# A change to a kernel

A Trainium2 kernel in Tile. Each change is traced through the code before it is run; then its result is given, and at the end why.

## The inputs

From the reference program:

~~~python
D_MODEL = 1024
BATCH = 1
SEQ = 256
DEPTH = 2
MEM_LEN = 256
HEAD_DIM = 64
SELF_WIDTH = 3 * D_MODEL // 4
N_MOBA_HEADS = SELF_WIDTH // HEAD_DIM
N_DIFF_HEADS = SELF_WIDTH // (2 * HEAD_DIM)
N_MEM_HEADS = 4
MEM_WIDTH = N_MEM_HEADS * HEAD_DIM
A_IN = 3 * SELF_WIDTH + MEM_WIDTH
B_IN = SELF_WIDTH + MEM_WIDTH
D_FF = 4 * D_MODEL
MOBA_BLOCK = 256
MOBA_TOPK = 3
Q_BLOCK = 128
MOBA_Q_CHUNK = 32
ROPE_THETA = 10000.0
EPS = 1e-6
NEG = -1e30
N_A_LAYERS = DEPTH // 2
N_B_LAYERS = DEPTH - N_A_LAYERS
kernel_name = "yoco_diffattn_moba_hybrid"
_drawn_inputs = setup_inputs
def setup_inputs(seed: int = 0) -> dict:
    key = jax.random.key(seed)
    ks = iter(jax.random.split(key, 40))
    def nrm(shape, scale):
        return jax.random.normal(next(ks), shape, jnp.float32) * scale
    def gain(shape):
        return 1.0 + nrm(shape, 0.02)
    NA, NBL, D = N_A_LAYERS, N_B_LAYERS, D_MODEL
    return {
        "x": nrm((BATCH, SEQ, D), 1.0),
        "mem": nrm((BATCH, MEM_LEN, D), 1.0),
        "a_norm_attn": gain((NA, D)),
        "a_w_in": nrm((NA, D, A_IN), D ** -0.5),
        "a_lambda": nrm((NA, 4, HEAD_DIM), 0.1),
        "a_subln": gain((NA, 2 * HEAD_DIM)),
        "a_mem_norm": gain((NA, D)),
        "a_w_mem_kv": nrm((NA, D, 2 * MEM_WIDTH), D ** -0.5),
        "a_w_out": nrm((NA, D, D), D ** -0.5),
        "a_norm_mlp": gain((NA, D)),
        "a_w_up": nrm((NA, D, D_FF), D ** -0.5),
        "a_w_down": nrm((NA, D_FF, D), D_FF ** -0.5),
        "kv_norm": gain((D,)),
        "w_kv": nrm((D, 2 * SELF_WIDTH), D ** -0.5),
        "b_norm_attn": gain((NBL, D)),
        "b_w_in": nrm((NBL, D, B_IN), D ** -0.5),
        "b_mem_norm": gain((NBL, D)),
        "b_w_mem_kv": nrm((NBL, D, 2 * MEM_WIDTH), D ** -0.5),
        "b_w_out": nrm((NBL, D, D), D ** -0.5),
        "b_norm_mlp": gain((NBL, D)),
        "b_w_up": nrm((NBL, D, D_FF), D ** -0.5),
        "b_w_down": nrm((NBL, D_FF, D), D_FF ** -0.5),
        "final_norm": gain((D,)),
    }
def setup_inputs(seed=0):
    import zlib
    import numpy as np
    out = dict(_drawn_inputs(seed))
    spreads = {}
    factors = {'a_lambda': 6.217,
     'a_subln': 3.739,
     'a_mem_norm': 8.0,
     'a_norm_mlp': 3.319,
     'kv_norm': 8.0,
     'b_norm_attn': 8.0,
     'b_mem_norm': 8.0,
     'b_norm_mlp': 13.358,
     'final_norm': 7.987}
    for name, (base, spread) in spreads.items():
        noise = np.random.default_rng([zlib.crc32(name.encode()), seed]).standard_normal(out[name].shape)
        drawn = base * np.exp(spread * noise) if base else spread * noise
        out[name] = __import__('jax').numpy.asarray(drawn.astype(out[name].dtype))
    for name, factor in factors.items():
        out[name] = (out[name] * factor).astype(out[name].dtype)
    return out
~~~

## The kernel

This version passes the check below.

~~~python
import math
from contextlib import ExitStack
import concourse.bass as bass
import concourse.tile as tile
from concourse import mybir
from concourse._compat import with_exitstack
F32 = mybir.dt.float32
F32R = mybir.dt.float32r
BF = mybir.dt.bfloat16
I32 = mybir.dt.int32
AF = mybir.ActivationFunctionType
OP = mybir.AluOpType
AX = mybir.AxisListType
D, S, FF = 1024, 256, 4096
KT = D // 128
EPS = 1e-6
LAM0 = 0.8 - 0.6 * math.exp(0.0)
GAINS = ("a_norm_attn", "a_mem_norm", "a_norm_mlp", "kv_norm", "b_norm_attn", "b_mem_norm",
         "b_norm_mlp", "final_norm")
NCHUNK = 192
CW = 1024
NW = 8
@with_exitstack
def tile_hybrid(ctx: ExitStack, tc: tile.TileContext, xt, memt, wall, gains, subln, lam, trig, out):
    nc = tc.nc
    const = ctx.enter_context(tc.tile_pool(name="const", bufs=1))
    wts = ctx.enter_context(tc.tile_pool(name="wts", bufs=1))
    work = ctx.enter_context(tc.tile_pool(name="work", bufs=1))
    psum = ctx.enter_context(tc.tile_pool(name="psum", bufs=1, space=bass.MemoryType.PSUM))
    pools = {}
    def acc(name):
        return psum.tile([128, 512], F32, name=name, tag="acc", bufs=4)
    def tps(name):
        return psum.tile([128, 512], F32, name=name, tag="tps", bufs=2)
    def sps(name):
        return psum.tile([128, 512], F32, name=name, tag="sps", bufs=2)
    def atile(shape, name, tag, bufs, dt=F32):
        return pools["a"].tile(shape, dt, name=name, tag=tag, bufs=bufs)
    state = {"i": 0}
    def chunk(pieces=1, dma_pieces=1):
        i = state["i"]
        state["i"] += 1
        w = wts.tile([128, CW], F32, name="w", tag="w", bufs=4)
        h = wts.tile([128, CW], F32R, name="wh", tag="wh", bufs=NW)
        l = wts.tile([128, CW], F32R, name="wl", tag="wl", bufs=NW)
        n = CW // dma_pieces
        for p in range(dma_pieces):
            nc.sync.dma_start(w[:, p * n:(p + 1) * n], wall[i][:, p * n:(p + 1) * n])
        n = CW // pieces
        for p in range(pieces):
            s = slice(p * n, (p + 1) * n)
            nc.scalar.copy(h[:, s], w[:, s])
            nc.vector.tensor_sub(l[:, s], w[:, s], h[:, s].bitcast(F32))
        return h, l
    def split_scaled(src, gain, h, l):
        nc.scalar.activation(h, src, AF.Copy, scale=gain)
        nc.vector.scalar_tensor_tensor(l, src, gain, h.bitcast(F32), op0=OP.mult, op1=OP.subtract)
    def split_pair(name, tag, pool):
        ts = [pool.tile([128, KT, S], F32R, name=name + c, tag=tag + c, bufs=1) for c in "hl"]
        return [[t[:, k] for k in range(KT)] for t in ts]
    def split_norm(src, gname, name, tag, pool):
        h, l = split_pair(name, tag, pool)
        for k in range(KT):
            split_scaled(src[:, k], g[gname][:, k:k + 1], h[k], l[k])
        return h, l
    def mem_split(gname, st, first=False):
        hs, ls = [], []
        for a in range(2):
            w = wts.tile([128, 4, S], F32, name="mw", tag="w", bufs=4)
            h = wts.tile([128, 4, S], F32R, name="mh", tag="wh", bufs=NW)
            l = wts.tile([128, 4, S], F32R, name="ml", tag="wl", bufs=NW)
            if first and a == 0:
                nc.sync.dma_start(w[:, 0:2], memt[:, 0:2])
                yield
                nc.sync.dma_start(w[:, 2:4], memt[:, 2:4])
            else:
                nc.sync.dma_start(w, memt[:, 4 * a:4 * a + 4])
            for i in range(4):
                k = 4 * a + i
                split_scaled(w[:, i], g[gname][:, k:k + 1], h[:, i], l[:, i])
                hs.append(h[:, i])
                ls.append(l[:, i])
            for i in range(4):
                if st is not None:
                    st.add(w[:, i])
            yield
        yield hs, ls
    def rsqrt(ms, n, name):
        y = work.tile([128, n], F32, name=name, tag="rs_y", bufs=8)
        t = work.tile([128, n], F32, name=name + "t", tag="rs_t", bufs=4)
        q = work.tile([128, n], F32, name=name + "q", tag="rs_q", bufs=4)
        nc.vector.tensor_scalar(y.bitcast(I32), ms.bitcast(I32), -0.5, float(0x5F3759DF), op0=OP.mult, op1=OP.add)
        nc.vector.tensor_mul(t, y, y)
        nc.vector.tensor_mul(t, t, ms)
        nc.vector.scalar_tensor_tensor(q, t, -10.0 / 3.0, t, op0=OP.add, op1=OP.mult)
        nc.vector.scalar_tensor_tensor(y, q, 5.0, y, op0=OP.add, op1=OP.mult)
        nc.vector.scalar_tensor_tensor(t, y, -0.5 * 0.375 ** 2, y, op0=OP.mult, op1=OP.mult)
        nc.vector.tensor_mul(t, t, ms)
        nc.vector.tensor_scalar(t, t, 0.375, 1.5 * 0.375, op0=OP.mult, op1=OP.add)
        nc.vector.tensor_mul(y, y, t)
        return y
    class Stats:
        def __init__(self, name, early=KT):
            self.name, self.n, self.early, self.ps = name, 0, early, None
            self.acc = work.tile([128, S], F32, name=name + "acc", tag="sqa", bufs=2)
        def add(self, src):
            self.n += 1
            if self.n == 1:
                nc.scalar.activation(self.acc, src, AF.Square)
                return
            sq = work.tile([128, S], F32, name="sq", tag="sq", bufs=3)
            nc.scalar.activation(sq, src, AF.Square)
            if self.n > self.early:
                self.mm(sq, False, self.n == KT)
                return
            nc.gpsimd.tensor_tensor(self.acc, self.acc, sq, op=OP.add)
            if self.n == self.early and self.early < KT:
                self.mm(self.acc, True, False)
        def mm(self, src, start, stop):
            if self.ps is None:
                self.ps = tps(self.name + "_ss")
            for h in range(2):
                nc.tensor.matmul(self.ps[:, h:h + 1], src[:, h * 128:(h + 1) * 128], ones[:, 0:1],
                                 start=start and h == 0, stop=stop, skip_group_check=True)
        def rstd(self, pool=None):
            if self.early == KT:
                self.mm(self.acc, True, True)
            ms = work.tile([128, 2], F32, name=self.name + "_ms", tag="ms", bufs=4)
            nc.vector.tensor_scalar(ms, self.ps[:, 0:2], 1.0 / D, EPS, op0=OP.mult, op1=OP.add)
            return rsqrt(ms, 2, self.name)
    def stats(src, name):
        st = Stats(name)
        for k in range(KT):
            st.add(src[:, k])
        return st.rstd()
    def bcast(col, name):
        ps = tps(name + "_bc")
        for h in range(2):
            dg = work.tile([128, 128], F32, name="dg", tag="dg", bufs=2)
            nc.vector.tensor_scalar_mul(dg, ident, col[:, h:h + 1])
            nc.tensor.matmul(ps[:, h * 128:(h + 1) * 128], ones, dg, start=True, stop=True)
        o = work.tile([128, S], F32, name=name, tag="bc", bufs=1)
        nc.vector.tensor_copy(o, ps[:, 0:S])
        return o
    def nat_block(parts, ch=None):
        if ch is None:
            ch = [chunk() for _ in range(4)]
        pss = [acc("nat"), acc("nat")]
        for xh, xl, c0, c1 in parts:
            for k in range(KT):
                wh, wl = ch[k // 2]
                o = (k % 2) * 512
                for hf in range(2):
                    ts = slice(hf * 128, (hf + 1) * 128)
                    for i, (a, b) in enumerate(((xh, wh), (xl, wh), (xh, wl))):
                        nc.tensor.matmul(pss[hf][:, c0:c1], a[k][:, ts], b[:, o + c0:o + c1],
                                         start=(k == 0 and i == 0), stop=(k == KT - 1 and i == 2))
        return pss
    def evac(ps, hf, r, name, tag, pool):
        v = pool.tile([128, 512], F32, name=name, tag=tag, bufs=1)
        nc.scalar.activation(v, ps, AF.Copy, scale=r[:, hf:hf + 1])
        return v
    def rope(ps, hf, r, name):
        z = atile([128, 8, 64], name, "rope", 4)
        t = atile([128, 8, 64], name + "t", "ropet", 1)
        pv = ps.rearrange("p (h e) -> p h e", h=8)
        c = r[:, hf:hf + 1]
        def b(a):
            return a[:, None, :].to_broadcast([128, 8, a.shape[-1]])
        cos, sin = trig_t[:, hf, 0], trig_t[:, hf, 1]
        nc.vector.scalar_tensor_tensor(z, pv, c, b(cos), op0=OP.mult, op1=OP.mult)
        nc.vector.scalar_tensor_tensor(t[:, :, 0:32], pv[:, :, 32:64], c, b(sin[:, 0:32]), op0=OP.mult, op1=OP.mult)
        nc.vector.scalar_tensor_tensor(t[:, :, 32:64], pv[:, :, 0:32], c, b(sin[:, 32:64]), op0=OP.mult, op1=OP.mult)
        nc.vector.tensor_add(z, z, t)
        return z.rearrange("p h e -> p (h e)")
    def scores(srcs, causal, name):
        ps = tps(name + "qkT")
        for i, s in enumerate(srcs):
            nc.tensor.transpose(ps[:, i * 128:(i + 1) * 128], s, ident)
        qk = atile([128, 512], name + "qk", "qk", 2)
        nc.scalar.copy(qk, ps)
        mx = work.tile([128, 2, 2], F32, name=name + "mx", tag="mx", bufs=4)
        ss = work.tile([128, 2, 2], F32, name=name + "ss", tag="ss", bufs=4)
        n0 = 128 if causal else 256
        p = []
        for hd in range(2):
            r = slice(hd * 64, hd * 64 + 64)
            ps = sps(name + "s")
            for qb, (off, n) in enumerate(((0, n0), (n0, 256))):
                nc.tensor.matmul(ps[:, off:off + n], qk[r, qb * 128:(qb + 1) * 128], qk[r, 256:256 + n],
                                 start=True, stop=not causal)
                if causal:
                    nc.tensor.matmul(ps[:, off + n - 128:off + n], ident_b, mask_b, start=False, stop=True)
            if causal:
                nc.vector.reduce_max(mx[:, 0, hd:hd + 1], ps[:, 0:128], axis=AX.X)
                nc.vector.reduce_max(mx[:, 1, hd:hd + 1], ps[:, 128:384], axis=AX.X)
            else:
                nc.vector.reduce_max(mx[:, :, hd], ps.rearrange("p (q n) -> p q n", q=2), axis=AX.X)
            nc.vector.tensor_scalar_mul(mx[:, :, hd], mx[:, :, hd], -0.125)
            pt = atile([128, 512], name + "p", "p", 4)
            for qb, (off, n) in enumerate(((0, n0), (n0, 256))):
                nc.scalar.activation(pt[:, off:off + n], ps[:, off:off + n], AF.Exp, scale=0.125,
                                     bias=mx[:, qb, hd:hd + 1], accum_out=ss[:, qb, hd:hd + 1])
            p.append(pt)
        rs = work.tile([128, 2, 2], F32, name=name + "rs", tag="rs", bufs=8)
        nc.vector.reciprocal(rs, ss)
        return p, rs
    def p_transpose(p, n, name, on_act):
        ps = tps(name + "_ps")
        for i in range(n):
            nc.tensor.transpose(ps[:, i * 128:(i + 1) * 128], p[:, i * 128:(i + 1) * 128], ident)
        o = atile([128, 128 * n], name, f"pT{n}", 8 if n == 3 else 2)
        if on_act:
            nc.scalar.copy(o, ps[:, :n * 128])
        else:
            nc.vector.tensor_copy(o, ps[:, :n * 128])
        return o
    def finish_o(o, kt, ohl, gain):
        oh, ol = ohl
        ps = tps("oT")
        for qb in range(2):
            nc.tensor.transpose(ps[:, qb * 128:(qb + 1) * 128], o[:, qb], ident)
        if gain is None:
            nc.scalar.copy(oh[kt], ps[:, 0:S])
            nc.vector.tensor_sub(ol[kt], ps[:, 0:S], oh[kt].bitcast(F32))
        else:
            split_scaled(ps[:, 0:S], gain, oh[kt], ol[kt])
    def plain_T(p, causal, name):
        return [p_transpose(p[hd], 3 if causal else 4, f"{name}T{hd}", hd) for hd in range(2)]
    def plain_out(pT, rs, v, vcol, causal, kt, ohl, name):
        ps = tps(name + "_o")
        for qb in range(2):
            for hd in range(2):
                o = ps[:, qb * 128 + hd * 64:qb * 128 + hd * 64 + 64]
                vc = slice(vcol + hd * 64, vcol + hd * 64 + 64)
                if causal:
                    blks = ((0, 0),) if qb == 0 else ((1, 0), (2, 1))
                else:
                    blks = ((2 * qb, 0), (2 * qb + 1, 1))
                for i, (b, kb) in enumerate(blks):
                    nc.tensor.matmul(o, pT[hd][:, b * 128:(b + 1) * 128], v[kb][:, vc],
                                     start=(i == 0), stop=(i == len(blks) - 1))
        o = atile([128, 2, 128], name, "o", 3)
        nc.vector.tensor_tensor(o.rearrange("p a (b e) -> p (a b) e", b=2),
                                ps[:, 0:256].rearrange("p (c e) -> p c e", c=4),
                                rs.rearrange("p a b -> p (a b)")[:, :, None].to_broadcast([128, 4, 64]), op=OP.mult)
        finish_o(o, kt, ohl, None)
    def diff_T(p, rs, name, on_act):
        sr = work.tile([128, 2], F32, name="sr", tag="sr", bufs=3)
        nc.vector.reciprocal(sr, rs[:, :, 0])
        nc.vector.tensor_mul(sr, rs[:, :, 1], sr)
        nc.vector.tensor_scalar_mul(sr, sr, nlam)
        for qb, c in enumerate((slice(0, 128), slice(128, 384))):
            nc.vector.scalar_tensor_tensor(p[0][:, c], p[1][:, c], sr[:, qb:qb + 1], p[0][:, c],
                                           op0=OP.mult, op1=OP.add)
        return p_transpose(p[0], 3, name + "T", on_act)
    def diff_out(wT, rs, v, vcol, kt, ohl, name):
        vc = slice(vcol, vcol + 128)
        ps = tps(name + "_o")
        nc.tensor.matmul(ps[:, 0:128], wT[:, 0:128], v[0][:, vc], start=True, stop=True)
        nc.tensor.matmul(ps[:, 128:256], wT[:, 128:256], v[0][:, vc], start=True, stop=False)
        nc.tensor.matmul(ps[:, 128:256], wT[:, 256:384], v[1][:, vc], start=False, stop=True)
        o = atile([128, 2, 128], name, "o", 3)
        nc.vector.tensor_tensor(o, ps[:, 0:256].rearrange("p (a e) -> p a e", a=2),
                                rs[:, :, 0:1].to_broadcast([128, 2, 128]), op=OP.mult)
        ms = work.tile([128, 2], F32, name=name + "ms", tag="msq", bufs=3)
        for qb in range(2):
            dump = work.tile([128, 128], F32, name="dump", tag="dump", bufs=2)
            nc.scalar.activation(dump, o[:, qb], AF.Square, accum_out=ms[:, qb:qb + 1])
        nc.vector.tensor_scalar(ms, ms, 1.0 / 128, EPS, op0=OP.mult, op1=OP.add)
        rr = rsqrt(ms, 2, "rr")
        nc.vector.tensor_tensor(o, o, rr[:, :, None].to_broadcast([128, 2, 128]), op=OP.mult)
        finish_o(o, kt, ohl, sub8)
    def out_proj(ohl, order, state):
        oh, ol = ohl
        if "ps" not in state:
            state["ps"] = [acc("op") for _ in range(4)]
            state["n"] = 0
        last = state["n"] + len(order) == KT
        ch = {k: chunk() for k in order}
        def one(k, m, first, stop):
            wh, wl = ch[k]
            ws = slice(m * 128, (m + 1) * 128)
            o = state["ps"][m // 2][:, (m % 2) * S:(m % 2 + 1) * S]
            for i, (a, b) in enumerate(((wh, oh), (wl, oh), (wh, ol))):
                nc.tensor.matmul(o, a[:, ws], b[k], start=(first and m % 2 == 0 and i == 0),
                                 stop=(stop and i == 2), skip_group_check=True)
        if not last:
            for k in order:
                for m in range(8):
                    one(k, m, state["n"] == 0, False)
                state["n"] += 1
            return
        for b in range(4):
            for k in order:
                for m in (2 * b, 2 * b + 1):
                    one(k, m, False, k == order[-1])
            ps = state["ps"][b]
            for m in (2 * b, 2 * b + 1):
                nc.vector.tensor_add(xT[:, m], xT[:, m], ps[:, (m % 2) * S:(m % 2 + 1) * S])
    def mlp(gname, name, done=None):
        with tc.tile_pool(name=name + "p", bufs=1) as pools["m"]:
            mlp_body(gname, name, done)
    def mlp_body(gname, name, done):
        xh, xl = split_norm(xT, gname, name, "xn", work)
        r = stats(xT, name)
        rb = bcast(r, name + "rb")
        uh, ul = [pools["m"].tile([128, 32, S], F32R, name="u" + c, tag="u" + c, bufs=1) for c in "hl"]
        for b in range(16):
            ps = acc("up")
            for mi in range(2):
                wh, wl = [t.rearrange("p (k c) -> p k c", k=8) for t in chunk()]
                for k in range(KT):
                    for i, (a, bb) in enumerate(((wh, xh), (wl, xh), (wh, xl))):
                        nc.tensor.matmul(ps[:, mi * S:(mi + 1) * S], a[:, k], bb[k],
                                         start=(k == 0 and i == 0), stop=(k == KT - 1 and i == 2))
            u = pools["m"].tile([128, 2, S], F32, name="u", tag="u", bufs=3)
            nc.vector.scalar_tensor_tensor(u, ps.rearrange("p (a s) -> p a s", a=2), 0.0,
                                           rb[:, None, :].to_broadcast([128, 2, S]), op0=OP.max, op1=OP.mult)
            nc.scalar.activation(u, u, AF.Square)
            nc.scalar.copy(uh[:, 2 * b:2 * b + 2], u)
            nc.vector.tensor_sub(ul[:, 2 * b:2 * b + 2], u, uh[:, 2 * b:2 * b + 2].bitcast(F32))
        for m in range(8):
            ps = acc("down")
            for c in range(4):
                wh, wl = [t.rearrange("p (k c) -> p k c", k=8) for t in chunk()]
                for kk in range(8):
                    k = c * 8 + kk
                    for i, (a, bb) in enumerate(((wh, uh), (wl, uh), (wh, ul))):
                        nc.tensor.matmul(ps[:, 0:S], a[:, kk], bb[:, k], start=(k == 0 and i == 0),
                                         stop=(k == 31 and i == 2))
            nc.vector.tensor_add(xT[:, m], xT[:, m], ps[:, 0:S])
            if done is not None:
                done(m)
    def mixer(name, diff, rx, qx, kx, mkv):
        ohl = split_pair("o" + name, "o", pools["a"])
        def qk_block():
            if qx is kx:
                pss = nat_block([qx + (0, 512)])
            else:
                pss = nat_block([qx + (0, 256), kx + (256, 512)])
            return [rope(pss[hf], hf, rx, f"z{name}{hf}") for hf in range(2)]
        def v_block(n):
            if qx is kx or n == 0:
                pss = nat_block([kx + (0, 512)])
            else:
                pss = nat_block([kx + (0, 256), qx + (256, 512)])
            return [evac(pss[hf], hf, rx, f"v{n}{hf}", f"v{n}{hf}", pools["a"]) for hf in range(2)]
        def first(z, pr):
            c = (pr % 2) * 128
            return scores([z[hf][:, o + c:o + c + 128] for o in (0, 256) for hf in range(2)], True, f"{name}{pr}")
        def turn(prs, pr):
            if diff:
                return diff_T(*prs, f"{name}o{pr}", pr % 2), prs[1]
            return plain_T(prs[0], True, f"{name}o{pr}"), prs[1]
        def second(prs, pr, v):
            (diff_out if diff else causal_out)(*prs, v, (pr % 4) * 128, pr, ohl, f"{name}o{pr}")
        def causal_out(pT, rs, v, vcol, kt, ohl, nm):
            plain_out(pT, rs, v, vcol, True, kt, ohl, nm)
        def mfirst(jm):
            c = 256 + jm * 128
            m = jm * 128
            srcs = [v1[0][:, c:c + 128], v1[1][:, c:c + 128], mkv[0][:, m:m + 128], mkv[1][:, m:m + 128]]
            return scores(srcs, False, f"{name}m{jm}")
        def msecond(prs, jm):
            pT = plain_T(prs[0], False, f"{name}mo{jm}")
            plain_out(pT, prs[1], mkv, 256 + jm * 128, False, 6 + jm, ohl, f"{name}mo{jm}")
        st = {}
        z = qk_block()
        s4 = first(z, 4)
        s5 = first(z, 5)
        v1 = v_block(1)
        s4 = turn(s4, 4)
        s5 = turn(s5, 5)
        second(s4, 4, v1)
        second(s5, 5, v1)
        m0 = mfirst(0)
        m1 = mfirst(1)
        z = qk_block()
        msecond(m0, 0)
        s0 = first(z, 0)
        msecond(m1, 1)
        s1 = first(z, 1)
        z = qk_block()
        s0 = turn(s0, 0)
        s2 = first(z, 2)
        s1 = turn(s1, 1)
        s3 = first(z, 3)
        s2 = turn(s2, 2)
        s3 = turn(s3, 3)
        v0 = v_block(0)
        for pr, sc in enumerate((s0, s1, s2, s3)):
            second(sc, pr, v0)
        out_proj(ohl, (4, 5, 6, 7), st)
        out_proj(ohl, (0, 1, 2, 3), st)
    NG = len(GAINS)
    xT = const.tile([128, KT, S], F32, name="xT")
    g_all = const.tile([128, NG, KT], F32, name="g_all")
    g = {n: g_all[:, i] for i, n in enumerate(GAINS)}
    nc.sync.dma_start(g_all, gains)
    jp = const.tile([128, 128], I32, name="jp")
    nc.gpsimd.iota(jp, pattern=[[1, 128]], base=0, channel_multiplier=-1)
    ident = const.tile([128, 128], F32, name="ident")
    nc.vector.tensor_scalar(ident, jp, 0.0, None, op0=OP.is_equal)
    ident_b = const.tile([128, 128], BF, name="ident_b")
    nc.vector.tensor_scalar(ident_b, jp, 0.0, None, op0=OP.is_equal)
    mask_b = const.tile([128, 128], BF, name="mask_b")
    nc.vector.tensor_scalar(mask_b, jp, 0.0, -1e30, op0=OP.is_gt, op1=OP.mult)
    ones = const.tile([128, 128], F32, name="ones")
    nc.vector.memset(ones, 1.0)
    trig_t = const.tile([128, 2, 2, 64], F32, name="trig_t")
    sub8 = const.tile([128, 1], F32, name="sub8")
    lam_t = const.tile([128, 4, 64], F32, name="lam_t")
    nlam = const.tile([128, 1], F32, name="nlam")
    mr = const.tile([128, 2], F32, name="mr")
    def mem_evac(pss, name):
        return [evac(pss[hf], hf, mr, f"mkv{hf}", f"mkv{hf}", pools["a"]) for hf in range(2)]
    with tc.tile_pool(name="attnA", bufs=1) as pools["a"]:
        mst = Stats("mr")
        steps = mem_split("a_mem_norm", mst, True)
        next(steps)
        ch = [chunk(2, 2)]
        next(steps)
        ch += [chunk(2)]
        next(steps)
        ch += [chunk(), chunk()]
        mh, ml = next(steps)
        nc.sync.dma_start(xT[:, 0:4], xt[:, 0:4])
        nc.sync.dma_start(xT[:, 4:8], xt[:, 4:8])
        pss = nat_block([(mh, ml, 0, 512)], ch)
        nc.vector.tensor_copy(mr, mst.rstd())
        mkv = mem_evac(pss, "a")
        xa = tuple(split_norm(xT, "a_norm_attn", "xa", "xn", work))
        nc.sync.dma_start(trig_t, trig)
        nc.sync.dma_start(sub8, subln)
        nc.sync.dma_start(lam_t, bass.AP(tensor=lam.tensor, offset=lam.offset, ap=[[0, 128], [64, 4], [1, 64]]))
        ra = stats(xT, "ra")
        nc.vector.tensor_scalar_mul(sub8, sub8, 1.0 - LAM0)
        lt = work.tile([128, 2, 64], F32, name="lt")
        lv = lam_t.rearrange("p (a b) e -> p a b e", b=2)
        nc.vector.tensor_mul(lt, lv[:, :, 0], lv[:, :, 1])
        ls = work.tile([128, 2], F32, name="ls")
        nc.vector.reduce_sum(ls, lt, axis=AX.X)
        le = work.tile([128, 2], F32, name="le")
        nc.scalar.activation(le, ls, AF.Exp)
        nc.vector.tensor_sub(nlam, le[:, 1:2], le[:, 0:1])
        nc.vector.tensor_scalar_add(nlam, nlam, -LAM0)
        mixer("a", True, ra, xa, xa, mkv)
    mlp("a_norm_mlp", "ma")
    with tc.tile_pool(name="attnB", bufs=1) as pools["a"]:
        *_, (mh, ml) = mem_split("b_mem_norm", None)
        mkv = mem_evac(nat_block([(mh, ml, 0, 512)]), "b")
        kn = tuple(split_norm(xT, "kv_norm", "xk", "xn", work))
        qn = tuple(split_norm(xT, "b_norm_attn", "xq", "xq", pools["a"]))
        rx = stats(xT, "rx")
        mixer("b", False, rx, qn, kn, mkv)
    fin = {}
    def final_tile(k):
        if k == 0:
            fin["st"] = Stats("rf", KT - 1)
            fin["ps"] = [sps("fin"), acc("fin"), sps("fin"), acc("fin")]
        fin["st"].add(xT[:, k])
        xg = work.tile([128, S], F32, name="xg", tag="xg", bufs=2)
        nc.scalar.activation(xg, xT[:, k], AF.Copy, scale=g["final_norm"][:, k:k + 1])
        for hf in range(2):
            nc.tensor.transpose(fin["ps"][hf * 2 + k // 4][:, (k % 4) * 128:(k % 4 + 1) * 128],
                                xg[:, hf * 128:(hf + 1) * 128], ident)
    mlp("b_norm_mlp", "mb", final_tile)
    r = fin["st"].rstd()
    tail = ctx.enter_context(tc.tile_pool(name="tail", bufs=1))
    for i in range(4):
        hf, c = divmod(i, 2)
        y = tail.tile([128, 512], F32, name="y", tag="y", bufs=4)
        if c:
            nc.vector.tensor_scalar_mul(y, fin["ps"][i], r[:, hf:hf + 1])
        else:
            nc.scalar.activation(y, fin["ps"][i], AF.Copy, scale=r[:, hf:hf + 1])
        nc.sync.dma_start(out[hf, :, c * 512:(c + 1) * 512], y)
def _layout(inp):
    import numpy as np
    def tok(a):
        return a.reshape(S, KT, 128).transpose(2, 1, 0)
    def nat(w):
        n = w.shape[1] // 512
        return w.reshape(4, 2, 128, n, 512).transpose(3, 0, 2, 1, 4).reshape(n * 4, 128, CW)
    def outp(w):
        return w.reshape(8, 128, CW)[[4, 5, 6, 7, 0, 1, 2, 3]]
    def up(w):
        return w.reshape(KT, 128, 32, 128).transpose(2, 1, 0, 3).reshape(32, 128, CW)
    def down(w):
        return w.reshape(4, 8, 128, 8, 128).transpose(3, 0, 2, 1, 4).reshape(32, 128, CW)
    def mix(q, k, v, qm):
        qk = [np.concatenate([q[:, j * 256:(j + 1) * 256], k[:, j * 256:(j + 1) * 256]], axis=1) for j in range(3)]
        return nat(np.concatenate([qk[2], v[:, 512:], qm, qk[0], qk[1], v[:, :512]], axis=1))
    aw, bw, kv = inp["a_w_in"][0], inp["b_w_in"][0], inp["w_kv"]
    wall = np.concatenate([
        nat(inp["a_w_mem_kv"][0]), mix(aw[:, :768], aw[:, 768:1536], aw[:, 1536:2304], aw[:, 2304:]), outp(inp["a_w_out"][0]),
        up(inp["a_w_up"][0]), down(inp["a_w_down"][0]),
        nat(inp["b_w_mem_kv"][0]), mix(bw[:, :768], kv[:, :768], kv[:, 768:], bw[:, 768:]), outp(inp["b_w_out"][0]), up(inp["b_w_up"][0]), down(inp["b_w_down"][0])], axis=0)
    assert wall.shape == (NCHUNK, 128, CW)
    gains = np.stack([inp[n].reshape(KT, 128) for n in GAINS], axis=0).transpose(2, 0, 1)
    half = 32
    inv = (np.float32(1.0) / (np.float32(10000.0) ** (np.arange(half, dtype=np.float32) / np.float32(half))))
    ang = np.arange(S, dtype=np.float32)[:, None] * inv.astype(np.float32)[None, :]
    c, s = np.cos(ang).astype(np.float32), np.sin(ang).astype(np.float32)
    trig = np.stack([np.concatenate([c, c], 1), np.concatenate([-s, s], 1)], axis=1)
    trig = trig.reshape(2, 128, 2, 64).transpose(1, 0, 2, 3)
    return {
        "xt": tok(inp["x"]), "memt": tok(inp["mem"]), "wall": wall, "gains": gains,
        "subln": inp["a_subln"].reshape(128, 1), "lam": inp["a_lambda"].reshape(4, 64), "trig": trig,
    }
def kernel(**inputs):
    import numpy as np
    import concourse.bacc as bacc
    from concourse.bass_utils import run_bass_kernel_spmd
    inp = {k: np.asarray(v) for k, v in inputs.items()}
    arrays = {k: np.ascontiguousarray(v) for k, v in _layout(inp).items()}
    nc = bacc.Bacc("TRN2", target_bir_lowering=False, num_devices=1)
    args = [nc.dram_tensor(k, a.shape, mybir.dt.from_np(a.dtype), kind="ExternalInput").ap()
            for k, a in arrays.items()]
    out = nc.dram_tensor("out", (2, 128, D), F32, kind="ExternalOutput").ap()
    with tile.TileContext(nc, schedule_with_timeline_sim=True) as tc:
        tile_hybrid(tc, *args, out)
    r = run_bass_kernel_spmd(nc, [arrays], core_ids=[0])
    return np.asarray(r.results[0]["out"]).reshape(1, S, D)
~~~

## The check

Each version is built for the chip and then run in the instruction-level simulator with its race detector on. The run must end, and the outputs must be finite and agree with the reference within bounds. A version can fail by a data race, a semaphore race, a deadlock, NaN or inf, wrong values, a read of memory that it has not written, or a refusal by the build. The simulator fills memory that was never written with NaN and refuses most reads of bytes that still belong to an earlier tile. Tile gives a tile its slot at its first write; tiles of one tag take their slots in the order in which the code first writes them, while other ready work may be reordered; a deadlock over slots is found when the kernel is built. The race detector takes semaphore waits and drains, with what follows from them, as order. Queue order serves between TensorE's matmuls and transposes, except in the row-tile case below; on another engine it does not order a compute instruction's write after an earlier compute instruction's read, whatever the distance. It also counts as data races, when nothing orders them, two engines on one PSUM bank and 32-partition quadrant, reads included; two matmuls from different row tiles of one tiling mode into one bank and quadrant; and two Pool instructions in which different Q7 cores both read or both write the same 16 partitions, the cores being counted from each operand's start partition. A wait on an engine's compute instruction covers its earlier compute instructions. Most reads of SBUF or PSUM bytes last written under another tensor's name are refused, padding included.

## Change 1, to the kernel above

~~~diff
--- before.py
+++ after.py
@@ -108,7 +108,7 @@
             if self.n == 1:
                 nc.scalar.activation(self.acc, src, AF.Square)
                 return
-            sq = work.tile([128, S], F32, name="sq", tag="sq", bufs=3)
+            sq = work.tile([128, S], F32, name="sq", tag="sq", bufs=2)
             nc.scalar.activation(sq, src, AF.Square)
             if self.n > self.early:
                 self.mm(sq, False, self.n == KT)
@@ -161,16 +161,16 @@
         nc.scalar.activation(v, ps, AF.Copy, scale=r[:, hf:hf + 1])
         return v
     def rope(ps, hf, r, name):
+        zs = atile([128, 8, 64], name + "s", "ropes", 1)
         z = atile([128, 8, 64], name, "rope", 4)
         t = atile([128, 8, 64], name + "t", "ropet", 1)
-        pv = ps.rearrange("p (h e) -> p h e", h=8)
-        c = r[:, hf:hf + 1]
+        nc.scalar.activation(zs, ps.rearrange("p (h e) -> p h e", h=8), AF.Copy, scale=r[:, hf:hf + 1])
         def b(a):
             return a[:, None, :].to_broadcast([128, 8, a.shape[-1]])
         cos, sin = trig_t[:, hf, 0], trig_t[:, hf, 1]
-        nc.vector.scalar_tensor_tensor(z, pv, c, b(cos), op0=OP.mult, op1=OP.mult)
-        nc.vector.scalar_tensor_tensor(t[:, :, 0:32], pv[:, :, 32:64], c, b(sin[:, 0:32]), op0=OP.mult, op1=OP.mult)
-        nc.vector.scalar_tensor_tensor(t[:, :, 32:64], pv[:, :, 0:32], c, b(sin[:, 32:64]), op0=OP.mult, op1=OP.mult)
+        for o in (0, 32):
+            nc.gpsimd.tensor_tensor(t[:, :, o:o + 32], zs[:, :, 32 - o:64 - o], b(sin[:, o:o + 32]), op=OP.mult)
+        nc.vector.tensor_tensor(z, zs, b(cos), op=OP.mult)
         nc.vector.tensor_add(z, z, t)
         return z.rearrange("p h e -> p (h e)")
     def scores(srcs, causal, name):
@@ -227,7 +227,7 @@
             split_scaled(ps[:, 0:S], gain, oh[kt], ol[kt])
     def plain_T(p, causal, name):
         return [p_transpose(p[hd], 3 if causal else 4, f"{name}T{hd}", hd) for hd in range(2)]
-    def plain_out(pT, rs, v, vcol, causal, kt, ohl, name):
+    def plain_out(pT, rs, v, vcol, causal, name):
         ps = tps(name + "_o")
         for qb in range(2):
             for hd in range(2):
@@ -240,11 +240,11 @@
                 for i, (b, kb) in enumerate(blks):
                     nc.tensor.matmul(o, pT[hd][:, b * 128:(b + 1) * 128], v[kb][:, vc],
                                      start=(i == 0), stop=(i == len(blks) - 1))
-        o = atile([128, 2, 128], name, "o", 3)
+        o = atile([128, 2, 128], name, "o", 4)
         nc.vector.tensor_tensor(o.rearrange("p a (b e) -> p (a b) e", b=2),
                                 ps[:, 0:256].rearrange("p (c e) -> p c e", c=4),
                                 rs.rearrange("p a b -> p (a b)")[:, :, None].to_broadcast([128, 4, 64]), op=OP.mult)
-        finish_o(o, kt, ohl, None)
+        return o
     def diff_T(p, rs, name, on_act):
         sr = work.tile([128, 2], F32, name="sr", tag="sr", bufs=3)
         nc.vector.reciprocal(sr, rs[:, :, 0])
@@ -254,23 +254,30 @@
             nc.vector.scalar_tensor_tensor(p[0][:, c], p[1][:, c], sr[:, qb:qb + 1], p[0][:, c],
                                            op0=OP.mult, op1=OP.add)
         return p_transpose(p[0], 3, name + "T", on_act)
-    def diff_out(wT, rs, v, vcol, kt, ohl, name):
-        vc = slice(vcol, vcol + 128)
-        ps = tps(name + "_o")
-        nc.tensor.matmul(ps[:, 0:128], wT[:, 0:128], v[0][:, vc], start=True, stop=True)
-        nc.tensor.matmul(ps[:, 128:256], wT[:, 128:256], v[0][:, vc], start=True, stop=False)
-        nc.tensor.matmul(ps[:, 128:256], wT[:, 256:384], v[1][:, vc], start=False, stop=True)
-        o = atile([128, 2, 128], name, "o", 3)
-        nc.vector.tensor_tensor(o, ps[:, 0:256].rearrange("p (a e) -> p a e", a=2),
-                                rs[:, :, 0:1].to_broadcast([128, 2, 128]), op=OP.mult)
-        ms = work.tile([128, 2], F32, name=name + "ms", tag="msq", bufs=3)
-        for qb in range(2):
-            dump = work.tile([128, 128], F32, name="dump", tag="dump", bufs=2)
-            nc.scalar.activation(dump, o[:, qb], AF.Square, accum_out=ms[:, qb:qb + 1])
+    def diff_out(prs, prl, v, name):
+        os_ = []
+        n = len(prl)
+        ms = work.tile([128, n, 2], F32, name=name + "ms", tag="msq", bufs=2)
+        for j, pr in enumerate(prl):
+            wT, rs = prs[j]
+            vc = slice((pr % 4) * 128, (pr % 4) * 128 + 128)
+            ps = tps(name + "_o")
+            nc.tensor.matmul(ps[:, 0:128], wT[:, 0:128], v[0][:, vc], start=True, stop=True)
+            nc.tensor.matmul(ps[:, 128:256], wT[:, 128:256], v[0][:, vc], start=True, stop=False)
+            nc.tensor.matmul(ps[:, 128:256], wT[:, 256:384], v[1][:, vc], start=False, stop=True)
+            o = atile([128, 2, 128], name, "o", 4)
+            for qb in range(2):
+                nc.scalar.activation(o[:, qb], ps[:, qb * 128:(qb + 1) * 128], AF.Copy, scale=rs[:, qb, 0:1])
+            for qb in range(2):
+                dump = work.tile([128, 128], F32, name="dump", tag="dump", bufs=2)
+                nc.scalar.activation(dump, o[:, qb], AF.Square, accum_out=ms[:, j, qb:qb + 1])
+            os_.append(o)
         nc.vector.tensor_scalar(ms, ms, 1.0 / 128, EPS, op0=OP.mult, op1=OP.add)
-        rr = rsqrt(ms, 2, "rr")
-        nc.vector.tensor_tensor(o, o, rr[:, :, None].to_broadcast([128, 2, 128]), op=OP.mult)
-        finish_o(o, kt, ohl, sub8)
+        rr = rsqrt(ms.rearrange("p a b -> p (a b)"), 2 * n, name + "rr")
+        for j in range(n):
+            nc.gpsimd.tensor_tensor(os_[j], os_[j], rr[:, 2 * j:2 * j + 2, None].to_broadcast([128, 2, 128]),
+                                    op=OP.mult)
+        return os_
     def out_proj(ohl, order, state):
         oh, ol = ohl
         if "ps" not in state:
@@ -332,67 +339,82 @@
             nc.vector.tensor_add(xT[:, m], xT[:, m], ps[:, 0:S])
             if done is not None:
                 done(m)
-    def mixer(name, diff, rx, qx, kx, mkv):
+    def mixer(name, diff, rx, qx, kx, mem_kv, first_ch=None):
         ohl = split_pair("o" + name, "o", pools["a"])
-        def qk_block():
+        def qk_block(ch=None):
             if qx is kx:
-                pss = nat_block([qx + (0, 512)])
+                pss = nat_block([qx + (0, 512)], ch)
             else:
-                pss = nat_block([qx + (0, 256), kx + (256, 512)])
-            return [rope(pss[hf], hf, rx, f"z{name}{hf}") for hf in range(2)]
+                pss = nat_block([qx + (0, 256), kx + (256, 512)], ch)
+            return [rope(pss[hf], hf, rx(), f"z{name}{hf}") for hf in range(2)]
         def v_block(n):
             if qx is kx or n == 0:
                 pss = nat_block([kx + (0, 512)])
             else:
                 pss = nat_block([kx + (0, 256), qx + (256, 512)])
-            return [evac(pss[hf], hf, rx, f"v{n}{hf}", f"v{n}{hf}", pools["a"]) for hf in range(2)]
+            return [evac(pss[hf], hf, rx(), f"v{n}{hf}", f"v{n}{hf}", pools["a"]) for hf in range(2)]
         def first(z, pr):
             c = (pr % 2) * 128
             return scores([z[hf][:, o + c:o + c + 128] for o in (0, 256) for hf in range(2)], True, f"{name}{pr}")
         def turn(prs, pr):
             if diff:
-                return diff_T(*prs, f"{name}o{pr}", pr % 2), prs[1]
+                return diff_T(*prs, f"{name}o{pr}", True), prs[1]
             return plain_T(prs[0], True, f"{name}o{pr}"), prs[1]
-        def second(prs, pr, v):
-            (diff_out if diff else causal_out)(*prs, v, (pr % 4) * 128, pr, ohl, f"{name}o{pr}")
-        def causal_out(pT, rs, v, vcol, kt, ohl, nm):
-            plain_out(pT, rs, v, vcol, True, kt, ohl, nm)
+        def second(prs, prl, v):
+            if diff:
+                return diff_out(prs, prl, v, f"{name}o{prl[0]}")
+            return [plain_out(*x, v, (pr % 4) * 128, True, f"{name}o{pr}") for x, pr in zip(prs, prl)]
+        def third(os_, prl):
+            for o, pr in zip(os_, prl):
+                finish_o(o, pr, ohl, sub8 if diff and pr < 6 else None)
         def mfirst(jm):
             c = 256 + jm * 128
             m = jm * 128
             srcs = [v1[0][:, c:c + 128], v1[1][:, c:c + 128], mkv[0][:, m:m + 128], mkv[1][:, m:m + 128]]
             return scores(srcs, False, f"{name}m{jm}")
+        def mturn(prs, jm):
+            return plain_T(prs[0], False, f"{name}mo{jm}"), prs[1]
         def msecond(prs, jm):
-            pT = plain_T(prs[0], False, f"{name}mo{jm}")
-            plain_out(pT, prs[1], mkv, 256 + jm * 128, False, 6 + jm, ohl, f"{name}mo{jm}")
+            return plain_out(*prs, mkv, 256 + jm * 128, False, f"{name}mo{jm}")
         st = {}
+        if not diff:
+            mkv = mem_kv()
+        z = qk_block(first_ch)
+        p4 = first(z, 4)
+        p5 = first(z, 5)
         z = qk_block()
-        s4 = first(z, 4)
-        s5 = first(z, 5)
+        t4 = turn(p4, 4)
+        p0 = first(z, 0)
+        t5 = turn(p5, 5)
+        p1 = first(z, 1)
         v1 = v_block(1)
-        s4 = turn(s4, 4)
-        s5 = turn(s5, 5)
-        second(s4, 4, v1)
-        second(s5, 5, v1)
+        o45 = second((t4, t5), (4, 5), v1)
+        t0 = turn(p0, 0)
+        t1 = turn(p1, 1)
+        z = qk_block()
+        third(o45, (4, 5))
+        p2 = first(z, 2)
+        p3 = first(z, 3)
+        if diff:
+            mkv = mem_kv()
         m0 = mfirst(0)
+        t2 = turn(p2, 2)
         m1 = mfirst(1)
-        z = qk_block()
-        msecond(m0, 0)
-        s0 = first(z, 0)
-        msecond(m1, 1)
-        s1 = first(z, 1)
-        z = qk_block()
-        s0 = turn(s0, 0)
-        s2 = first(z, 2)
-        s1 = turn(s1, 1)
-        s3 = first(z, 3)
-        s2 = turn(s2, 2)
-        s3 = turn(s3, 3)
+        t3 = turn(p3, 3)
         v0 = v_block(0)
-        for pr, sc in enumerate((s0, s1, s2, s3)):
-            second(sc, pr, v0)
-        out_proj(ohl, (4, 5, 6, 7), st)
-        out_proj(ohl, (0, 1, 2, 3), st)
+        m0 = mturn(m0, 0)
+        o01 = second((t0, t1), (0, 1), v0)
+        m1 = mturn(m1, 1)
+        mo0 = msecond(m0, 0)
+        o23 = second((t2, t3), (2, 3), v0)
+        third(o01, (0, 1))
+        mo1 = msecond(m1, 1)
+        third((mo0,), (6,))
+        out_proj(ohl, (4, 5), st)
+        third(o23, (2, 3))
+        third((mo1,), (7,))
+        out_proj(ohl, (0, 1), st)
+        out_proj(ohl, (2, 3, 6, 7), st)
     NG = len(GAINS)
     xT = const.tile([128, KT, S], F32, name="xT")
     g_all = const.tile([128, NG, KT], F32, name="g_all")
@@ -416,21 +438,16 @@
     def mem_evac(pss, name):
         return [evac(pss[hf], hf, mr, f"mkv{hf}", f"mkv{hf}", pools["a"]) for hf in range(2)]
     with tc.tile_pool(name="attnA", bufs=1) as pools["a"]:
-        mst = Stats("mr")
-        steps = mem_split("a_mem_norm", mst, True)
-        next(steps)
-        ch = [chunk(2, 2)]
-        next(steps)
-        ch += [chunk(2)]
-        next(steps)
-        ch += [chunk(), chunk()]
-        mh, ml = next(steps)
-        nc.sync.dma_start(xT[:, 0:4], xt[:, 0:4])
-        nc.sync.dma_start(xT[:, 4:8], xt[:, 4:8])
-        pss = nat_block([(mh, ml, 0, 512)], ch)
-        nc.vector.tensor_copy(mr, mst.rstd())
-        mkv = mem_evac(pss, "a")
-        xa = tuple(split_norm(xT, "a_norm_attn", "xa", "xn", work))
+        xh, xl = split_pair("xa", "xn", work)
+        first_ch = []
+        for k in range(KT):
+            if k in (0, 1, 2, 4):
+                n = max(k, 1)
+                nc.sync.dma_start(xT[:, k:k + n], xt[:, k:k + n])
+            if k in (0, 2, 4, 6):
+                first_ch.append(chunk(2, 2 if k == 0 else 1))
+            split_scaled(xT[:, k], g["a_norm_attn"][:, k:k + 1], xh[k], xl[k])
+        xa = (xh, xl)
         nc.sync.dma_start(trig_t, trig)
         nc.sync.dma_start(sub8, subln)
         nc.sync.dma_start(lam_t, bass.AP(tensor=lam.tensor, offset=lam.offset, ap=[[0, 128], [64, 4], [1, 64]]))
@@ -445,15 +462,27 @@
         nc.scalar.activation(le, ls, AF.Exp)
         nc.vector.tensor_sub(nlam, le[:, 1:2], le[:, 0:1])
         nc.vector.tensor_scalar_add(nlam, nlam, -LAM0)
-        mixer("a", True, ra, xa, xa, mkv)
+        def mem_a():
+            mst = Stats("mr")
+            *_, (mh, ml) = mem_split("a_mem_norm", mst)
+            pss = nat_block([(mh, ml, 0, 512)])
+            nc.vector.tensor_copy(mr, mst.rstd())
+            return mem_evac(pss, "a")
+        mixer("a", True, lambda: ra, xa, xa, mem_a, first_ch)
     mlp("a_norm_mlp", "ma")
     with tc.tile_pool(name="attnB", bufs=1) as pools["a"]:
-        *_, (mh, ml) = mem_split("b_mem_norm", None)
-        mkv = mem_evac(nat_block([(mh, ml, 0, 512)]), "b")
+        rb_ = {}
+        def mem_b():
+            *_, (mh, ml) = mem_split("b_mem_norm", None)
+            r = mem_evac(nat_block([(mh, ml, 0, 512)]), "b")
+            return r
+        def rx():
+            if "r" not in rb_:
+                rb_["r"] = stats(xT, "rx")
+            return rb_["r"]
         kn = tuple(split_norm(xT, "kv_norm", "xk", "xn", work))
         qn = tuple(split_norm(xT, "b_norm_attn", "xq", "xq", pools["a"]))
-        rx = stats(xT, "rx")
-        mixer("b", False, rx, qn, kn, mkv)
+        mixer("b", False, rx, qn, kn, mem_b)
     fin = {}
     def final_tile(k):
         if k == 0:
@@ -484,7 +513,7 @@
         n = w.shape[1] // 512
         return w.reshape(4, 2, 128, n, 512).transpose(3, 0, 2, 1, 4).reshape(n * 4, 128, CW)
     def outp(w):
-        return w.reshape(8, 128, CW)[[4, 5, 6, 7, 0, 1, 2, 3]]
+        return w.reshape(8, 128, CW)[[4, 5, 0, 1, 2, 3, 6, 7]]
     def up(w):
         return w.reshape(KT, 128, 32, 128).transpose(2, 1, 0, 3).reshape(32, 128, CW)
     def down(w):
@@ -492,11 +521,17 @@
     def mix(q, k, v, qm):
         qk = [np.concatenate([q[:, j * 256:(j + 1) * 256], k[:, j * 256:(j + 1) * 256]], axis=1) for j in range(3)]
         return nat(np.concatenate([qk[2], v[:, 512:], qm, qk[0], qk[1], v[:, :512]], axis=1))
+    def mix(q, k, v, qm, mem, first):
+        qk = [np.concatenate([q[:, j * 256:(j + 1) * 256], k[:, j * 256:(j + 1) * 256]], axis=1) for j in range(3)]
+        b = [qk[2], qk[0], v[:, 512:], qm, qk[1], v[:, :512]]
+        b.insert(0 if first else 5, mem)
+        return nat(np.concatenate(b, axis=1))
     aw, bw, kv = inp["a_w_in"][0], inp["b_w_in"][0], inp["w_kv"]
     wall = np.concatenate([
-        nat(inp["a_w_mem_kv"][0]), mix(aw[:, :768], aw[:, 768:1536], aw[:, 1536:2304], aw[:, 2304:]), outp(inp["a_w_out"][0]),
-        up(inp["a_w_up"][0]), down(inp["a_w_down"][0]),
-        nat(inp["b_w_mem_kv"][0]), mix(bw[:, :768], kv[:, :768], kv[:, 768:], bw[:, 768:]), outp(inp["b_w_out"][0]), up(inp["b_w_up"][0]), down(inp["b_w_down"][0])], axis=0)
+        mix(aw[:, :768], aw[:, 768:1536], aw[:, 1536:2304], aw[:, 2304:], inp["a_w_mem_kv"][0], False),
+        outp(inp["a_w_out"][0]), up(inp["a_w_up"][0]), down(inp["a_w_down"][0]),
+        mix(bw[:, :768], kv[:, :768], kv[:, 768:], bw[:, 768:], inp["b_w_mem_kv"][0], True),
+        outp(inp["b_w_out"][0]), up(inp["b_w_up"][0]), down(inp["b_w_down"][0])], axis=0)
     assert wall.shape == (NCHUNK, 128, CW)
     gains = np.stack([inp[n].reshape(KT, 128) for n in GAINS], axis=0).transpose(2, 0, 1)
     half = 32
~~~

### Trace

1. Hunks, in order.
   - `sq`: bufs 3 to 2.
   - `rope`: new tile `zs`, tag `ropes`, 1 slot of 2048 B. ScalarE evacuates the PSUM block, Pool makes the sine products into `t`, and VectorE makes the cosine product.
   - `plain_out`: returns `o`, whose tag `o` goes from 3 to 4 slots.
   - `diff_out`: handles two pairs, with `ms` `[128,2,2]`, one `rsqrt` of 4 columns, and a Pool multiply.
   - `mixer`: new order of `first`, `turn`, `second`, `third`, with `mturn` split from `msecond`; `mkv` comes from a callable; out_proj runs in three parts.
   - Layer A prologue: loads `xT` in pieces and collects `first_ch`; `mem_a` is deferred. Layer B: `mem_b` and a lazy `rx`.
   - `_layout`: new `outp` order, a second `mix` that replaces the first, and a new order in `wall`.

2. Do the weights arrive in the order in which they are consumed? Layer A takes qk(4,5), qk(0,1), v1+qm, qk(2,3), mem, v0. The list `[qk[2], qk[0], v[:,512:], qm, qk[1], v[:,:512]]` with `insert(5, mem)` gives qk2, qk0, v1, qm, qk1, mem, v0, which matches. Layer B has mem at 0, and `mem_kv()` runs first under `if not diff`. The out projection consumes 4,5,0,1,2,3,6,7, the same as `outp`. The chunk order closes.

3. Prologue pieces: k=0 loads tile 0, k=1 loads tile 1, k=2 loads 2..3, k=4 loads 4..7. Each tile is written before its `split_scaled`. `first_ch` gets 4 chunks. `stats(xT, "ra")` follows the loads.

4. Rope operands: Pool reads `zs` and `trig_t`, both SBUF, and writes `t`, SBUF. For o=0 it reads columns 32..63 with sin 0..31; for o=32 it reads columns 0..31 with sin 32..63. That is the old arithmetic with the row scale applied first. The Trainium skill bars GpSimd from PSUM, and no Pool operand lies there. The two Pool instructions write disjoint halves of `t` from the same start partition. Closed.

5. Space, layer B, bytes per partition.
   - const: 8192+256+512+512+256+256+512+1024+32+1024+32+32 = 12640.
   - wts: (4+8+8)·4096 = 81920.
   - work: xn 16384, sqa 2048, sq 2048, dg 1024, bc 1024, dump 1024, xg 2048, small tiles about 1888; 27488.
   - attnB: o pair 16384, rope 8192, ropet 2048, ropes 2048, qk 4096, p 8192, pT3 12288, pT4 4096, o 4096, mkv 4096, v 8192, xq 16384; 90112.
   - The total is 212160 against about 212,800 bytes. It fits by about 650 B. The smaller `sq` helps make the room.

6. Tag `p`, 4 slots. p4 and p5 fill it; `turn(p4)` comes before `first(z,0)`, and `turn(p5)` before `first(z,1)`. Later p2 and p3 fill it, and then `mfirst(0)` wants two more before `turn(p2, 2)` in the code. Does this lock? The m0 Exp waits for a slot. At that point m0's `qkT` tile has been released by `nc.scalar.copy(qk, ps)`, and in PSUM m0 holds only `sps` tiles. `turn(p2)` needs one `tps` slot and one `pT3` slot of 8, and both can be had. It depends on nothing of m0's, so it can be scheduled ahead and frees p2's tiles. Closed through reordering.

7. Tag `rs`: at most 0,1,2,3,m0,m1 are live, 6 of 8. Tag `pT3` in layer B: t0..t3 hold 2 each, 8 of 8, with t4 and t5 released by `second`. Tag `rope`: three blocks of 2 over 4 slots, and block 1 is finished by then. These close.

8. Tag `pT4` is given by `o = atile([128, 128 * n], name, f"pT{n}", 8 if n == 3 else 2)`, so n=4 has two slots. `mturn` calls `plain_T(prs[0], False, ...)`, which makes two tiles, hd 0 and hd 1. The code order is now:
   `m0 = mturn(m0, 0)`; `o01 = second(...)`; `m1 = mturn(m1, 1)`; `mo0 = msecond(m0, 0)`.
   After `mturn(m0)` both slots hold moT0 and moT1 of jm=0. Their only readers are the matmuls in `plain_out` from `msecond(m0, 0)`, through `pT[hd][:, b*128:...]`, so neither slot is free before those run.

9. Can `msecond(m0, 0)` be hoisted ahead of `mturn(m1)`, as in step 6? Its first instruction writes `ps = tps(name + "_o")`. `tps` has `bufs=2`, and tiles of one tag are first written in code order. Just before it in that order stand the two `p_transpose` tiles of `mturn(m1)`; call them A (hd 0) and B (hd 1). The `tps` tiles of `second` for pairs 0 and 1 stand before A. They are released once their ScalarE copies run, since those copies need only `o` slots 1 and 2 of 4 with o45 already gone through `third`. So A takes one slot, B takes the other, and C, the `_o` tile of mo0, is next.

10. The circle:
   - A is released only when its copy into a `pT4` tile has read it: `nc.vector.tensor_copy(o, ps[:, :n * 128])` for hd 0. That copy is the first write of the third `pT4` tile and needs a slot.
   - B is released only by `nc.scalar.copy(o, ps[:, :n * 128])` into the fourth `pT4` tile, with the same need.
   - The `pT4` slots come free only after mo0's four output groups have been multiplied into C.
   - C needs a `tps` slot, and A and B hold both.
   Nothing else can free either tag. The later `tps` users, from `second((t2,t3))` and `third(o01)` on, stand after C in the tag's order.

11. Does timing offer a way out? C cannot be first written before A and B, so no schedule gives it a slot while the third `pT4` tile is unplaced. In the old code `msecond` held `plain_T` and `plain_out` together, so two `pT4` slots were enough; the split breaks that pairing. Layer A already reaches this, since `mturn` uses `plain_T` whether or not `diff` is set.

12. Remaining places. Tag `o`: o0, o1, mo0, o2 fill four slots, and o3 waits for `third(o01)`. o3's PSUM tile would hold one `tps` slot and `finish_o` would use the other, so that one resolves. For out_proj, `state["n"]` runs 2, 4, 8; `last` holds only for the third call, and the start flag only for k=4. `sub8` is applied for pr<6 only, as before.

13. Weighing: layout, operands and space close, the space narrowly. The `pT4`/`tps` circle is certain on every schedule and is met when the schedule of layer A is built. The forecast is a slot deadlock.

Verdict before the run: it deadlocks (chance of passing: 4 in 100).

### Result

The version deadlocked.

~~~text
DeadlockException: Deadlock detected!
Tile amo1T0_1171 (needed by I-1172, InstTensorCopy from kernel.py::216) is waiting for a slot of tag 'pT4' of pool 'attnA' (bufs=2); all of that tag's slots are held by amo0T0_1119, amo0T1_1126.
Tile amo0_o_1180 (needed by I-1181, InstMatmult from kernel.py::241) is waiting for a slot of tag 'tps' of pool 'psum' (bufs=2); all of that tag's slots are held by amo1T0_ps_1166, amo1T1_ps_1173.
Tile wh_1663 (needed by I-1666, InstTensorCopy from kernel.py::52) is waiting for a slot of tag 'wh' (without tag= or offset=, a tile's tag is its name) of pool 'wts' (bufs=8); all of that tag's slots are held by wh_1335, wh_1341, wh_1395, wh_1401, wh_1407, wh_1413, wh_1597, wh_1627.
Tile w_1794 (needed by I-1797, InstDMACopy from kernel.py::48) is waiting for a slot of tag 'w' (without tag= or offset=, a tile's tag is its name) of pool 'wts' (bufs=4); all of that tag's slots are held by w_1662, w_1692, w_1728, w_1758.
If the tiles on a line above must be live at the same time, raise bufs= for their tag or give some of them another tag.
  line 557, in kernel: with tile.TileContext(nc, schedule_with_timeline_sim=True) as tc:
~~~

## Trying a fix

Steps 8 to 10 found this fault: amo0T0_1119 and amo0T1_1126 hold both `pT4` slots, so amo1T0_1171 waits; amo1T0_ps_1166 and amo1T1_ps_1173 hold both `tps` slots, so amo0_o_1180 waits. The `wh` and `w` lines fit weights queued behind that circle.

~~~diff
--- before.py
+++ after.py
@@ -405,6 +405,6 @@
         m0 = mturn(m0, 0)
         o01 = second((t0, t1), (0, 1), v0)
+        mo0 = msecond(m0, 0)
         m1 = mturn(m1, 1)
-        mo0 = msecond(m0, 0)
         o23 = second((t2, t3), (2, 3), v0)
         third(o01, (0, 1))
~~~

With `msecond(m0, 0)` first, its `tps` tile precedes both transposes of m1, so its matmuls can release the two `pT4` slots. The `o` order stays o0, o1, mo0, o2, o3, mo1; o3 waits for `third(o01, (0, 1))`, whose transpose can use the other `tps` slot. Space stays at step 5's 212160 of about 212,800 bytes, where raising `pT4` to four would add 4096. The remaining risk is a hidden fault in layer B or a race in the new Pool work. Chance of passing: 88 in 100.

The patched version passed the check.

The pass confirms that the order of `msecond(m0, 0)` and `mturn(m1, 1)` was the fault, and that no second one stood behind it for the check; the patched version was not run on a chip. The patch cures the fault by order. It keeps the rest of the change, and gives up only having m1's transposes ahead of mo0's matmuls. `mturn(m1, 1)` could stand later still, after `second((t2, t3), (2, 3), v0)`, which no run tested.

## Why change 1 failed

The deciding rule comes from the check's statement: tiles of one tag are first written in the order in which the code writes them, so mo0's `_o` tile cannot pass m1's two transposes in tag `tps`. Before the change, `msecond` ran `plain_T` and `plain_out` together, so each pair's matmuls came before the next pair's transposes, and two `pT4` slots sufficed.

On a chip. The build stops while the instructions are being ordered, so no program exists and nothing reaches a chip.

The trace in hindsight. Steps 8 to 11 decided it, and they hold. Step 12 is inexact in one place: `state["n"]` stands at 2 and 4 after the first two calls and never becomes 8, since the last call does not raise it; 8 is only the sum `state["n"] + len(order)` that sets `last`. Step 6 gives `turn(p2)` one `pT3` slot, which is layer A's count; in layer B `plain_T` takes two, and step 7's count for that layer has room for them. Step 5 recounts to 212160 bytes against about 212,800, about 650 left; the patched version alters no tile size and builds, so the fit is settled. It also settles that the waits closed in step 6 (`p`), step 7 (`pT3`, `rope`, `rs`) and step 12 (`o`) resolve, and its right values bear out the chunk order of step 2.

To carry over. When a helper that makes tiles and consumes them is split and a second producer is moved between the halves, count the slots of the produced tag, then check whether the consumer's own output tile stands behind the new producer's tiles in another tag with too few slots.
